# A change to a kernel

A Trainium2 kernel in raw Bass. Each change is traced through the code before it is run; then its result is given, and at the end why.

## The inputs

From the reference program:

~~~python
D_MODEL = 1024
BATCH = 1
SEQ = 512
DEPTH = 1
MLA_HEADS = 8
MLA_NOPE_DIM = 64
MLA_ROPE_DIM = 32
MLA_V_DIM = 64
MLA_Q_RANK = 256
MLA_KV_RANK = 128
MOBA_HEADS = 8
MOBA_HEAD_DIM = 64
MOBA_BLOCK = 256
MOBA_TOPK = 3
MOBA_Q_CHUNK = 32
D_FF = 4 * D_MODEL
ROPE_THETA = 10000.0
NORM_EPS = 1e-6
Q_BLOCK = 128
NEG_INF = -1e30
MLA_WIDTH = MLA_HEADS * MLA_V_DIM
MOBA_WIDTH = MOBA_HEADS * MOBA_HEAD_DIM
MIX_WIDTH = MLA_WIDTH + MOBA_WIDTH
IN_COLS = MLA_Q_RANK + MLA_KV_RANK + MLA_ROPE_DIM + 3 * MOBA_WIDTH
kernel_name = 'hymba_mla_moba_sandwich_layer'
_drawn_inputs = setup_inputs
def setup_inputs(seed: int = 0) -> dict:
    key = jax.random.key(seed)
    ks = jax.random.split(key, 14)
    def nrm(k, shape, scale):
        return jax.random.normal(k, shape, jnp.float32) * scale
    def gain(k, n):
        return 1.0 + 0.05 * jax.random.normal(k, (DEPTH, n), jnp.float32)
    return {
        'x': nrm(ks[0], (BATCH, SEQ, D_MODEL), 1.0),
        'attn_pre_g': gain(ks[1], D_MODEL),
        'w_in': nrm(ks[2], (DEPTH, D_MODEL, IN_COLS), D_MODEL ** -0.5),
        'mla_q_norm_g': gain(ks[3], MLA_Q_RANK),
        'w_mla_q_up': nrm(ks[4], (DEPTH, MLA_Q_RANK, MLA_HEADS * (MLA_NOPE_DIM + MLA_ROPE_DIM)), MLA_Q_RANK ** -0.5),
        'mla_kv_norm_g': gain(ks[5], MLA_KV_RANK),
        'w_mla_kv_up': nrm(ks[6], (DEPTH, MLA_KV_RANK, MLA_HEADS * (MLA_NOPE_DIM + MLA_V_DIM)), MLA_KV_RANK ** -0.5),
        'w_out': nrm(ks[7], (DEPTH, MIX_WIDTH, D_MODEL), MIX_WIDTH ** -0.5),
        'attn_post_g': gain(ks[8], D_MODEL),
        'mlp_pre_g': gain(ks[9], D_MODEL),
        'w_up': nrm(ks[10], (DEPTH, D_MODEL, D_FF), D_MODEL ** -0.5),
        'w_down': nrm(ks[11], (DEPTH, D_FF, D_MODEL), D_FF ** -0.5),
        'mlp_post_g': gain(ks[12], D_MODEL),
    }
def setup_inputs(seed=0):
    import zlib
    import numpy as np
    out = dict(_drawn_inputs(seed))
    spreads = {}
    factors = {}
    for name, (base, spread) in spreads.items():
        noise = np.random.default_rng([zlib.crc32(name.encode()), seed]).standard_normal(out[name].shape)
        drawn = base * np.exp(spread * noise) if base else spread * noise
        out[name] = __import__('jax').numpy.asarray(drawn.astype(out[name].dtype))
    for name, factor in factors.items():
        out[name] = (out[name] * factor).astype(out[name].dtype)
    return out
~~~

## The kernel

This version passes the check below. Parts that the changes do not touch are left out, as marked.

~~~python
from contextlib import ExitStack
import concourse.bass as bass
from concourse import mybir
F32 = mybir.dt.float32
F32R = mybir.dt.float32r
BF16 = mybir.dt.bfloat16
ALU = mybir.AluOpType
ACT = mybir.ActivationFunctionType
AX_X = mybir.AxisListType.X
P = 128
EPS = 1e-6
NEG = -1e30
NOPE, ROPE, VD = 64, 32, 64
HEADS = 8
MOBA_D = 64
TOP = 512
def build(nc, x, attn_pre_g, w_in, mla_q_norm_g, w_mla_q_up, mla_kv_norm_g, w_mla_kv_up, w_out,
          attn_post_g, mlp_pre_g, w_up, w_down, mlp_post_g, rope_table, out):
    S, D = x.shape[1], x.shape[2]
    F = w_up.shape[2]
    QR, KVR = w_mla_q_up.shape[1], w_mla_kv_up.shape[1]
    NT = S // P
    ND = D // P
    NF = F // P
    CA = QR + KVR + ROPE
    HW = HEADS * MOBA_D
    QH = NOPE + ROPE
    CW = 2048
    NH = 2 * HEADS
    SCALE = [float(QH) ** -0.5] * HEADS + [float(MOBA_D) ** -0.5] * HEADS
    assert (S, D, F, NT, CA) == (512, 1024, 4096, 4, 416)
    x_v = x[0].rearrange("(t p) d -> t p d", p=P)
    out_v = out[0].rearrange("(t p) d -> t p d", p=P)
    w_in_v = w_in[0].rearrange("(k p) n -> p k n", p=P)
# ... lines 35 to 38 left out
    IN_CH = [0, 1, 2, 3, 4, 5, 8, 9]
    Q_CH, KV_CH = 6, 7
    OUT_CH = [10, 11, 12, 13]
    UP_CH = 14
    DOWN_CH = UP_CH + NF // 2
    NO = len(OUT_CH)
    GROUP_COLS = [(0, CA), (CA, HW), (CA + HW, HW), (CA + 2 * HW, HW)]
    TRI = NT * (NT + 1) // 2 * P
    with ExitStack() as ctx:
        def sb(name, shape, dt=F32, stack=ctx):
            return stack.enter_context(nc.sbuf_tensor(name, shape, dt))
        def sem(name):
            return ctx.enter_context(nc.semaphore(name))
        uT_hi = sb("uT_hi", [P, ND, S], F32R)
        uT_lo = sb("uT_lo", [P, ND, S], F32R)
        raw = [sb(f"w_raw{i}", [P, CW]) for i in range(2)]
        w_hi = [sb(f"w_hi{i}", [P, CW], F32R) for i in range(2)]
        w_lo = [sb(f"w_lo{i}", [P, CW], F32R) for i in range(2)]
        g_in = sb("g_in", [P, ND])
        g_up = sb("g_up", [P, ND])
        ident = sb("ident", [P, P])
# ... lines 60 to 62 left out
        stat = sb("stat", [P, 6, NT, 4])
# ... lines 64 to 71 left out
        wo_hi = [sb(f"wo_hi{i}", [P, CW], F32R, stack=att) for i in range(2)]
        wo_lo = [sb(f"wo_lo{i}", [P, CW], F32R, stack=att) for i in range(2)]
# ... lines 74 to 76 left out
            x_sb = sb("x_sb", [P, NT, D], stack=start)
# ... lines 78 to 100 left out
        h_sb = sb("h_sb", [P, NT, D])
# ... lines 102 to 104 left out
        post_g = sb("post_g", [P, D])
        un = sb("un", [P, D])
        ps = [ctx.enter_context(nc.psum_tensor(f"bank{b}", [P, TOP], F32)) for b in range(8)]
        x_in = [sem(f"x{t}_in") for t in range(NT)]
        h_in = [sem(f"h{t}_in") for t in range(NT)]
        g_in_in, g_up_in, g_post_in = sem("g_in_in"), sem("g_up_in"), sem("g_post_in")
        tab_in, lat_in = sem("tab_in"), sem("lat_in")
        raw_in = [sem(f"raw{i}_in") for i in range(2)]
        wh_ready = sem("wh_ready")
        w_ready = sem("w_ready")
        wo_hi_ready = sem("wo_hi_ready")
        wo_ready = sem("wo_ready")
        w_used = sem("w_used")
        zeroed, consts = sem("zeroed"), sem("consts")
        sq = sem("sq")
        pool_step = sem("pool_step")
        dve_step = sem("dve_step")
        rstd = sem("rstd")
        uT_full = sem("uT_full")
        uh = sem("uh")
        ul = sem("ul")
        proj = sem("proj")
# ... lines 127 to 133 left out
        qup, qup_c, q_roped = sem("qup"), sem("qup_c"), sem("q_roped")
        v_full, vh, vl = sem("v_full"), sem("vh"), sem("vl")
        qT_full, qh, ql = sem("qT_full"), sem("qh"), sem("ql")
        kT_full, kh, kl = sem("kT_full"), sem("kh"), sem("kl")
# ... lines 138 to 142 left out
        y_s = sem("y_s")
        h_ready = sem("h_ready")
# ... lines 145 to 147 left out
        def p_off(t):
            return P * (t * (t + 1) // 2)
        PT_OFF = [0, TOP, 2 * TOP, 2 * TOP - P]
        def slot(i):
            return i % 2 if i < HEADS else (i // 2) % 2
        def before(i):
            return i - 2 if i <= HEADS else i - 3
        def prepared(i):
            return i < NH and (i < HEADS or i % 2 == 0)
        def preps(i):
            return i + 1 if i < HEADS else HEADS + (i - HEADS) // 2 + 1
        def qk_banks(i):
            return [(0, 1), (2, 3)][i] if i < 2 else (3, 7)
        S_AT = [(0, 0), (1, 0), (0, P), (2, 0)]
        S_ORDER = [3, 1, 0, 2]
        PT_AT = [(3, 0), (4, 0), (5, 0), (4, 3 * P)]
        PT_ORDER = [0, 1, 3, 2]
        PT_COPY = [(3, 0, TOP), (4, TOP, TOP), (5, 2 * TOP, 2 * P)]
        PIECE = 512
        OUT_PIECES = {i: [2 * (i - 8), 2 * (i - 8) + 1] for i in range(8, NH)}
        block = ctx.enter_context(nc.Block())
        @block.sync
        def _(sp):
            def chunk(r, src, n):
                if r - 2 in OUT_CH:
                    sp.wait_ge(wo_ready, OUT_CH.index(r - 2) + 1)
                elif r >= 2:
                    sp.wait_ge(w_ready, r - 1)
                k = src.shape[1]
                dst = raw[r % 2][:, 0:n].rearrange("p (k n) -> p k n", k=k)
                sp.dma_start(dst, src).then_inc(raw_in[r % 2], 16)
            def in_chunk(i):
                g, part = i // 2, i % 2
                c0, n = GROUP_COLS[g]
                chunk(IN_CH[i], w_in_v[:, 4 * part:4 * part + 4, c0:c0 + n], 4 * n)
            sp.dma_start(x_sb[:, 0, :], x_v[0]).then_inc(x_in[0], 16)
            in_chunk(0)
            for t in range(1, NT):
                sp.dma_start(x_sb[:, t, :], x_v[t]).then_inc(x_in[t], 16)
            in_chunk(1)
            sp.dma_start(rope_sb[:, :, :], rope_table.rearrange("(t p) c -> p t c", p=P)).then_inc(tab_in, 16)
            sp.dma_start(lat_g[:, 0:QR], mla_q_norm_g.to_broadcast([P, QR])).then_inc(lat_in, 16)
            sp.dma_start(lat_g[:, QR:], mla_kv_norm_g.to_broadcast([P, KVR])).then_inc(lat_in, 16)
            for i in range(2, 6):
                in_chunk(i)
            sp.dma_start(g_up[:, :], mlp_pre_g[0].rearrange("(k p) -> p k", p=P), allow_slow_non_contiguous=True).then_inc(g_up_in, 16)
            chunk(Q_CH, w_q_v, 2 * HEADS * QH)
            chunk(KV_CH, w_mla_kv_up.rearrange("o p n -> p o n"), HEADS * P)
            in_chunk(6)
            in_chunk(7)
            for i, r in enumerate(OUT_CH):
                chunk(r, w_out_v[:, 2 * i:2 * i + 2, :], CW)
            sp.wait_ge(o_full, NH)
            for t in range(NT):
                sp.dma_start(h_sb[:, t, :], x_v[t]).then_inc(h_in[t], 16)
            sp.dma_start(post_g[:, :], attn_post_g.to_broadcast([P, D])).then_inc(g_post_in, 16)
            for j in range(2):
                chunk(UP_CH + j, w_up_v[:, :, 256 * j:256 * j + 256], CW)
            with sp.Fori(1, NF // 4) as i:
                for j in range(2):
                    sp.wait_ge(w_ready, i * 2 + (UP_CH + j - 1 - NO))
                    sp.dma_start(raw[j][:, :].rearrange("p (k n) -> p k n", k=ND),
                                 w_up_v[:, :, bass.ds(i * 512 + j * 256, 256)]).then_inc(raw_in[j], 16)
            with sp.Fori(0, NF // 4) as i:
                for j in range(2):
                    sp.wait_ge(w_ready, i * 2 + (DOWN_CH + j - 1 - NO))
                    sp.dma_start(raw[j][:, :].rearrange("p (k n) -> p k n", k=2),
                                 w_down_v[:, bass.ds(i * 4 + 2 * j, 2), :]).then_inc(raw_in[j], 16)
            sp.wait_ge(y_s, 2 * NT)
            sp.dma_start(post_g[:, :], mlp_post_g.to_broadcast([P, D])).then_inc(g_post_in, 16)
            for n in range(2 * NT):
                t, c = n // 2, TOP * (n % 2)
                sp.wait_ge(h_ready, 2 * NT + n + 1)
                sp.dma_start(out_v[t][:, c:c + TOP], h_sb[:, t, c:c + TOP]).then_inc(out_done, 16)
            sp.wait_ge(out_done, 16 * 2 * NT)
        @block.gpsimd
        def _(pool):
# ... lines 225 to 235 left out
            def step(ins):
                own[0] += 1
                ins.then_inc(pool_step, 1)
                pool.wait_ge(pool_step, own[0])
            def rms(norm, t, n, n_sq, parts=1, by=None, squared=False):
# ... lines 241 to 248 left out
                if by is not None or squared:
                    step(last)
                    last = nc.gpsimd.tensor_tensor(s[:, 3:4], s[:, 3:4], s[:, 3:4] if squared else by, ALU.mult)
                last.then_inc(rstd, 1)
            for t in range(NT):
                rms(0, t, D, t + 1)
# ... lines 255 to 257 left out
            for n in range(2 * NT):
                t = n % NT
                pool.wait_ge(rope_m, n + 1)
                nc.gpsimd.tensor_tensor((mq_nat, mk_nat)[n // NT][:, t, :], rt1[:, n % 2, :], rt2[:, n % 2, :],
                                        ALU.add).then_inc(roped, 1)
            def out_piece(n):
                per = CW // PIECE
                c, w = n // per, slice(PIECE * (n % per), PIECE * (n % per) + PIECE)
                hi, lo = (w_hi[c], w_lo[c]) if c < 2 else (wo_hi[c - 2], wo_lo[c - 2])
                pool.wait_ge(wo_hi_ready, n + 1)
                last = nc.gpsimd.tensor_tensor(lo[:, w], raw[c % 2][:, w], hi[:, w].bitcast(F32), ALU.subtract)
                if n % per == per - 1:
                    last.then_inc(wo_ready, 1)
            for i in range(NH):
                for n in OUT_PIECES.get(i - 1, []):
                    out_piece(n)
                for n, t in enumerate(S_ORDER):
                    pool.wait_ge(s_ri, 2 * i + (1 if n == 0 else 2))
                    pr = probs[i % 2][:, p_off(t):p_off(t) + P * (t + 1)]
                    nc.gpsimd.tensor_tensor(pr, pr, ri[:, i % 2, t:t + 1].to_broadcast([P, P * (t + 1)]),
                                            ALU.mult).then_inc(s_norm, 1)
            for n in OUT_PIECES[NH - 1]:
                out_piece(n)
# ... lines 281 to 287 left out
        def _(act):
            act.dma_start(g_in[:, :], attn_pre_g[0].rearrange("(k p) -> p k", p=P), allow_slow_non_contiguous=True).then_inc(g_in_in, 16)
            SLOT_LEFT = {2: (w_used, 1), 3: (proj, NT), 4: (w_used, 2), 5: (proj, 2 * NT), 6: (w_used, 3),
                         8: (qup, 2 * NT), 9: (proj, 3 * NT), 10: (w_used, 4), 11: (proj, 4 * NT),
                         12: (kT_full, HEADS), 13: (kT_full, HEADS), 14: (w_used, 5), 15: (w_used, 6)}
            def arrived(r):
                act.wait_ge(raw_in[r % 2], 16 * (r // 2 + 1))
                if r in SLOT_LEFT:
                    act.wait_ge(*SLOT_LEFT[r])
            def hi_part(out, whole, scale=1.0):
                return nc.scalar.activation(out, whole, ACT.Copy, scale=scale)
            def in_hi(i):
                r, n = IN_CH[i], GROUP_COLS[i // 2][1]
                arrived(r)
                for k in range(4):
                    w, kg = slice(n * k, n * k + n), 4 * (i % 2) + k
                    last = hi_part(w_hi[r % 2][:, w], raw[r % 2][:, w], g_in[:, kg:kg + 1])
                last.then_inc(wh_ready, 1)
            squares = [0]
            def square(src, norm, t, col, scale=1.0):
                if squares[0]:
                    act.wait_ge(sq, squares[0])
                squares[0] += 1
                nc.scalar.activation(junk[:, 0:src.shape[1]], src, ACT.Square, scale=scale,
                                     accum_out=stat[:, norm, t, col:col + 1]).then_inc(sq, 1)
            def transposed_hi(n0, t):
                for b in range(2):
                    act.wait_ge(uT_full, n0 + 2 * t + b + 1)
                    hi_part(uT_hi[:, 4 * b:4 * b + 4, P * t:P * t + P],
                            ps[2 * t + b][:, :].rearrange("p (k n) -> p k n", k=4)).then_inc(uh, 1)
            transposed_hi(0, 0)
            act.wait_ge(g_in_in, 16)
            in_hi(0)
            for t in range(1, NT):
                transposed_hi(0, t)
            in_hi(1)
            for t in range(NT):
                act.wait_ge(x_in[t], 16)
                square(x_sb[:, t, :], 0, t, 0)
            in_hi(2)
            for t in range(NT):
                r = stat[:, 0, t, 3:4]
                act.wait_ge(rstd, t + 1)
                act.wait_ge(proj, t + 1)
                square(ps[t][:, 0:QR], 1, t, 0, r)
                square(ps[t][:, QR:QR + KVR], 2, t, 0, r)
                hi_part(kr[:, t, :], ps[t][:, QR + KVR:CA], r).then_inc(kr_c, 1)
            in_hi(3)
            in_hi(4)
            for j in range(3):
                act.wait_ge(cT_full, j + 1)
                hi_part(cT_hi[:, j, :], ps[j][:, :]).then_inc(ch, 1)
            act.wait_ge(krT_full, 1)
            for i in range(2):
                hi_part(kT_hi[i][NOPE:QH, :], ps[3][0:ROPE, :]).then_inc(krh, 1)
            in_hi(5)
            arrived(Q_CH)
            hi_part(w_hi[Q_CH % 2][:, 0:2 * HEADS * QH], raw[Q_CH % 2][:, 0:2 * HEADS * QH]).then_inc(wh_ready, 1)
            arrived(KV_CH)
            hi_part(wkv_hi[:, :], raw[KV_CH % 2][:, 0:HEADS * P]).then_inc(wh_ready, 1)
            for n in range(2 * NT):
                act.wait_ge(qup, n + 1)
                nc.scalar.copy(q_nat[:, n // 2, 4 * QH * (n % 2):4 * QH * (n % 2 + 1)],
                               ps[n][:, 0:4 * QH]).then_inc(qup_c, 1)
                if n == 3:
                    in_hi(6)
            for t in range(NT):
                act.wait_ge(v_full, t + 1)
                hi_part(v_hi[:, 0, t, :], ps[t][:, :]).then_inc(vh, 1)
            in_hi(7)
            def q_part(i):
                if prepared(i):
                    act.wait_ge(qT_full, preps(i))
                    if i >= 2:
                        act.wait_ge(s_full, 3 * (before(i) + 1))
                    rows = QH if i < HEADS else P
                    hi_part(qT_hi[slot(i)][0:rows, :], ps[qk_banks(i)[0]][0:rows, :]).then_inc(qh, 1)
            def k_part(i):
                if prepared(i):
                    act.wait_ge(kT_full, preps(i))
                    rows = NOPE if i < HEADS else P
                    hi_part(kT_hi[slot(i)][0:rows, :], ps[qk_banks(i)[1]][0:rows, :]).then_inc(kh, 1)
            def exps(i):
                if i >= 2:
                    act.wait_ge(pT_full, 3 * (i - 1))
                for j, t in enumerate(S_ORDER):
                    act.wait_ge(s_nb, 2 * i + (1 if j == 0 else 2))
                    b, c = S_AT[t]
                    n = P * (t + 1)
                    nc.scalar.activation(probs[i % 2][:, p_off(t):p_off(t) + n], ps[b][:, c:c + n], ACT.Exp,
                                         bias=nb[:, i % 2, t:t + 1], scale=SCALE[i],
                                         accum_out=rs[:, i % 2, t:t + 1]).then_inc(s_exp, 1)
            def p_part(i):
                if i >= 1:
                    act.wait_ge(o_full, i)
                for n, (b, c, w) in enumerate(PT_COPY):
                    act.wait_ge(pT_full, 3 * i + n + 1)
                    hi_part(pT_hi[:, c:c + w], ps[b][:, 0:w]).then_inc(ph, 1)
            def o_part(i):
                act.wait_ge(o_full, i + 1)
                r0 = VD * (i % 2)
                hi_part(uT_hi[r0:r0 + VD, i // 2, :], ps[6][0:VD, :]).then_inc(oh, 1)
            def out_piece(n):
                per = CW // PIECE
                c, w = n // per, slice(PIECE * (n % per), PIECE * (n % per) + PIECE)
                if n % per == 0:
                    arrived(OUT_CH[c])
                hi = w_hi[OUT_CH[c] % 2] if c < 2 else wo_hi[c - 2]
                hi_part(hi[:, w], raw[OUT_CH[c] % 2][:, w]).then_inc(wo_hi_ready, 1)
            for i in (0, 1):
                q_part(i)
                k_part(i)
            exps(0)
            for t in range(NT):
                act.wait_ge(proj, 3 * NT + t + 1)
                hi_part(v_hi[:, 1, t, :], ps[4 + t][:, :], stat[:, 0, t, 3:4]).then_inc(vh, 1)
            q_part(2)
            for i in range(NH + 1):
# ... lines 406 to 415 left out
            def mlp_hi(j, r, gains=True):
                act.wait_ge(raw_in[j], (r - j) * 8 + 16)
                if gains:
                    for k in range(ND):
                        w = slice(256 * k, 256 * k + 256)
                        last = hi_part(w_hi[j][:, w], raw[j][:, w], g_up[:, k:k + 1])
                else:
                    last = hi_part(w_hi[j][:, :], raw[j][:, :])
                last.then_inc(wh_ready, 1)
# ... lines 425 to 428 left out
            def y_squares(norm, n, t, scale=1.0):
                for b in range(2):
                    act.wait_ge(y_full, 2 * n + b + 1)
                    square(ps[2 * t + b][:, :], norm, t, b, scale)
# ... lines 433 to 439 left out
            def up_step(i, first=False, last=False):
                for j in range(2):
                    if not (first and j == 0):
                        act.wait_ge(up_full, i * 4 + 2 * j)
                        mlp_hi(1 - j, i * 2 + (UP_CH + j + 1), not (last and j == 1))
                    for m in range(2):
                        act.wait_ge(up_full, i * 4 + (2 * j + m + 1))
                        if not (first and j == 0):
                            act.wait_ge(a_ready, i * 4 + (2 * j + m - 1))
                        nc.scalar.activation(relu[:, m, :], ps[2 * j + m][:, :], ACT.Relu).then_inc(relu_c, 1)
# ... lines 450 to 455 left out
            def down_hi(j, c):
                mlp_hi(j, c + DOWN_CH, False)
                hi_part(a_hi[j][:, :, :], act_sb[:, bass.ds(c * 2, 2), :]).then_inc(ah, 1)
# ... lines 459 to 469 left out
        def _(dve):
            own = [0]
            def step(ins):
                own[0] += 1
                ins.then_inc(dve_step, 1)
                dve.wait_ge(dve_step, own[0])
            def lo_part(out, whole, hi):
                return nc.vector.tensor_tensor(out, whole, hi.bitcast(F32), ALU.subtract)
            def lo_scaled(out, whole, scale, hi):
                return nc.vector.scalar_tensor_tensor(out=out, in0=whole, scalar=scale, in1=hi.bitcast(F32),
                                                      op0=ALU.mult, op1=ALU.subtract)
            def in_lo(i):
                r, n = IN_CH[i], GROUP_COLS[i // 2][1]
                dve.wait_ge(wh_ready, r + 1)
                for k in range(4):
                    w, kg = slice(n * k, n * k + n), 4 * (i % 2) + k
                    last = lo_scaled(w_lo[r % 2][:, w], raw[r % 2][:, w], g_in[:, kg:kg + 1], w_hi[r % 2][:, w])
                last.then_inc(w_ready, 1)
            def transposed_lo(n0, t):
                for b in range(2):
                    dve.wait_ge(uh, n0 + 2 * t + b + 1)
                    sl = (slice(None), slice(4 * b, 4 * b + 4), slice(P * t, P * t + P))
                    lo_part(uT_lo[sl], ps[2 * t + b][:, :].rearrange("p (k n) -> p k n", k=4), uT_hi[sl]).then_inc(ul, 1)
            transposed_lo(0, 0)
            in_lo(0)
            for t in range(1, NT):
                transposed_lo(0, t)
            in_lo(1)
            in_lo(2)
            dve.wait_ge(lat_in, 32)
            for t in range(NT):
                dve.wait_ge(kr_c, t + 1)
                for norm, c0, n in ((1, 0, QR), (2, QR, KVR)):
                    dve.wait_ge(rstd, NT + 2 * t + norm)
                    nc.vector.scalar_tensor_tensor(out=cn[:, t, c0:c0 + n], in0=ps[t][:, c0:c0 + n],
                                                   scalar=stat[:, norm, t, 3:4], in1=lat_g[:, c0:c0 + n],
                                                   op0=ALU.mult, op1=ALU.mult).then_inc(cn_ready, 1)
            in_lo(3)
            dve.wait_ge(tab_in, 16)
            cosM, sinM = rope_sb[:, :, 0:32], rope_sb[:, :, 32:96]
            cosL, sinL = rope_sb[:, :, 96:112], rope_sb[:, :, 112:144]
            def pairs(a, d):
                return a.rearrange("p t (s d) -> p t s d", s=2, d=d)
# ... lines 513 to 520 left out
            def rotate(n):
                t, group = n % NT, 1 + n // NT
                r = stat[:, 0, t, 3:4]
                dve.wait_ge(proj, NT * group + t + 1)
                if n >= 2:
                    dve.wait_ge(roped, n - 1)
                src = ps[4 + t][:, :].rearrange("p (h s d) -> p h s d", h=HEADS, s=2)
                o1 = rt1[:, n % 2, :].rearrange("p (g d) -> p g d", d=32)
                o2 = rt2[:, n % 2, :].rearrange("p (h s d) -> p h s d", h=HEADS, s=2)
                def product(o, i, table, g):
                    return nc.vector.scalar_tensor_tensor(out=o, in0=i, scalar=r, op0=ALU.mult, op1=ALU.mult,
                                                          in1=table.unsqueeze(1).to_broadcast([P, g, 32]))
                product(o1, ps[4 + t][:, :].rearrange("p (g d) -> p g d", d=32), cosM[:, t, :], 2 * HEADS)
                for s in range(2):
                    last = product(o2[:, :, s, :], src[:, :, 1 - s, :], sinM[:, t, 32 * s:32 * s + 32], HEADS)
                last.then_inc(rope_m, 1)
# ... lines 537 to 539 left out
            for j in range(3):
                dve.wait_ge(ch, j + 1)
                lo_part(cT_lo[:, j, :], ps[j][:, :], cT_hi[:, j, :]).then_inc(cl, 1)
            dve.wait_ge(krh, 2)
            for i in range(2):
                lo_part(kT_lo[i][NOPE:QH, :], ps[3][0:ROPE, :], kT_hi[i][NOPE:QH, :]).then_inc(krl, 1)
            in_lo(5)
            dve.wait_ge(wh_ready, Q_CH + 1)
            w = slice(0, 2 * HEADS * QH)
            lo_part(w_lo[Q_CH % 2][:, w], raw[Q_CH % 2][:, w], w_hi[Q_CH % 2][:, w]).then_inc(w_ready, 1)
            dve.wait_ge(wh_ready, KV_CH + 1)
            lo_part(wkv_lo[:, :], raw[KV_CH % 2][:, 0:HEADS * P], wkv_hi[:, :]).then_inc(w_ready, 1)
            for t in range(NT):
                rotate(NT + t)
            dve.wait_ge(roped, 2 * NT)
            for t in range(NT):
                dve.wait_ge(qup_c, 2 * t + 2)
                q4 = q_nat[:, t, :].rearrange("p (h c) -> p h c", c=QH)[:, :, NOPE:QH].rearrange("p h (s d) -> p h s d", s=2)
# ... lines 558 to 564 left out
                                                   ALU.mult)
                step(last)
                nc.vector.tensor_tensor(q4, m1, m2, ALU.add).then_inc(q_roped, 1)
                if t == 1:
                    in_lo(6)
            for t in range(NT):
                dve.wait_ge(vh, t + 1)
                lo_part(v_lo[:, 0, t, :], ps[t][:, :], v_hi[:, 0, t, :]).then_inc(vl, 1)
            in_lo(7)
            def maxes(i, tiles):
                for t in tiles:
                    n = S_ORDER.index(t)
                    b, c = S_AT[t]
                    dve.wait_ge(s_full, 3 * i + min(n + 1, 3))
                    last = nc.vector.reduce_max(mx[:, i % 2, t:t + 1], ps[b][:, c:c + P * (t + 1)], AX_X)
                    if n in (0, 3):
                        step(last)
                        w = slice(t, t + 1) if n == 0 else slice(0, 3)
                        nc.vector.tensor_scalar(nb[:, i % 2, w], mx[:, i % 2, w], -SCALE[i], None,
                                                ALU.mult).then_inc(s_nb, 1)
            def inverse_sums(i, n):
                dve.wait_ge(s_exp, NT * i + (1, NT)[n])
                if i >= 2:
                    dve.wait_ge(s_norm, NT * (i - 1))
                w = (slice(3, 4), slice(0, 3))[n]
                nc.vector.reciprocal(ri[:, i % 2, w], rs[:, i % 2, w]).then_inc(s_ri, 1)
            def q_part(i):
                if prepared(i):
                    dve.wait_ge(qh, preps(i))
                    rows = QH if i < HEADS else P
                    s = slot(i)
                    lo_part(qT_lo[s][0:rows, :], ps[qk_banks(i)[0]][0:rows, :], qT_hi[s][0:rows, :]).then_inc(ql, 1)
            def k_part(i):
                if prepared(i):
                    dve.wait_ge(kh, preps(i))
                    rows = NOPE if i < HEADS else P
                    s = slot(i)
                    lo_part(kT_lo[s][0:rows, :], ps[qk_banks(i)[1]][0:rows, :], kT_hi[s][0:rows, :]).then_inc(kl, 1)
            def p_part(i):
                for n, (b, c, w) in enumerate(PT_COPY):
                    dve.wait_ge(ph, 3 * i + n + 1)
                    lo_part(pT_lo[:, c:c + w], ps[b][:, 0:w], pT_hi[:, c:c + w]).then_inc(pl, 1)
            def o_part(i):
                dve.wait_ge(oh, i + 1)
                r0 = VD * (i % 2)
                lo_part(uT_lo[r0:r0 + VD, i // 2, :], ps[6][0:VD, :], uT_hi[r0:r0 + VD, i // 2, :]).then_inc(ol, 1)
# ... lines 611 to 633 left out
            def mlp_lo(j, r, gains=True):
                dve.wait_ge(wh_ready, r + (1 - NO))
                if gains:
                    for k in range(ND):
                        w = slice(256 * k, 256 * k + 256)
                        last = lo_scaled(w_lo[j][:, w], raw[j][:, w], g_up[:, k:k + 1], w_hi[j][:, w])
                else:
                    last = lo_part(w_lo[j][:, :], raw[j][:, :], w_hi[j][:, :])
                last.then_inc(w_ready, 1)
            for j in range(2):
                mlp_lo(j, UP_CH + j)
            halves = [0]
            def scaled(norm, t, n_rstd, n_g):
                dve.wait_ge(g_post_in, n_g)
                dve.wait_ge(rstd, n_rstd)
                for b in range(2):
                    w = slice(TOP * b, TOP * b + TOP)
                    if halves[0] >= 2:
                        dve.wait_ge(h_ready, halves[0] - 1)
                    halves[0] += 1
                    nc.vector.scalar_tensor_tensor(out=un[:, w], in0=ps[2 * t + b][:, :], scalar=stat[:, norm, t, 3:4],
                                                   in1=post_g[:, w], op0=ALU.mult, op1=ALU.mult).then_inc(y_s, 1)
                    dve.wait_ge(y_s, halves[0])
                    nc.vector.tensor_tensor(h_sb[:, t, w], h_sb[:, t, w], un[:, w], ALU.add).then_inc(h_ready, 1)
            for t in range(NT):
                dve.wait_ge(h_in[t], 16)
                scaled(3, t, 3 * NT + t + 1, 16)
                if t >= 1:
                    transposed_lo(2 * NT, t - 1)
            transposed_lo(2 * NT, NT - 1)
            def up_step(i, first=False, last=False):
                for j in range(2):
                    if not (first and j == 0):
                        mlp_lo(1 - j, i * 2 + (UP_CH + j + 1), not (last and j == 1))
                    for m in range(2):
                        dve.wait_ge(relu_c, i * 4 + (2 * j + m + 1))
                        nc.vector.tensor_tensor(act_sb[:, bass.ds(i * 4 + (2 * j + m), 1), :], relu[:, m:m + 1, :],
                                                relu[:, m:m + 1, :], ALU.mult).then_inc(a_ready, 1)
            def down_a(j, c):
                dve.wait_ge(ah, c + 1)
                lo_part(a_lo[j][:, :, :], act_sb[:, bass.ds(c * 2, 2), :], a_hi[j][:, :, :]).then_inc(al, 1)
            up_step(0, first=True)
            down_a(0, 0)
# ... lines 677 to 679 left out
            def down_lo(j, c):
                mlp_lo(j, c + DOWN_CH, False)
                down_a(j, c)
            down_lo(1, 1)
            with dve.Fori(1, NF // 4) as i:
                for j in range(2):
                    down_lo(j, i * 2 + j)
            for t in range(NT):
                scaled(5, t, 5 * NT + t + 1, 32)
        @block.tensor
        def _(pe):
            def mm3(out, lh, ll, rh, rl, start, stop):
                nc.tensor.matmul(out, lh, rh, start=start, stop=False)
                nc.tensor.matmul(out, lh, rl, start=False, stop=False)
                return nc.tensor.matmul(out, ll, rh, start=False, stop=stop)
            def transposes(src, t):
                for k in range(ND):
                    last = nc.tensor.transpose(ps[2 * t + k // 4][:, P * (k % 4):P * (k % 4) + P],
                                               src[:, t, P * k:P * k + P], ident[:, :])
                    if k % 4 == 3:
                        last.then_inc(uT_full, 1)
            def group(g, before_tile):
                n = GROUP_COLS[g][1]
                for part in range(2):
                    r = IN_CH[2 * g + part]
                    for t in range(NT):
                        before_tile(part, t)
                        if t == 0:
                            pe.wait_ge(w_ready, r + 1)
                        tok = slice(P * t, P * t + P)
                        for k in range(4):
                            w = slice(n * k, n * k + n)
                            last = mm3(ps[4 * (g > 0) + t][:, 0:n], uT_hi[:, 4 * part + k, tok], uT_lo[:, 4 * part + k, tok],
                                       w_hi[r % 2][:, w], w_lo[r % 2][:, w], part == 0 and k == 0, part == 1 and k == 3)
                        if part == 1:
                            last.then_inc(proj, 1)
                    if part == 0:
                        last.then_inc(w_used, 1)
            def input_tile(t):
                pe.wait_ge(x_in[t], 16)
                transposes(x_sb, t)
            def before_latents(part, t):
                if part == 0:
                    if t == 0:
                        input_tile(0)
                    if t + 1 < NT:
                        input_tile(t + 1)
                    pe.wait_ge(ul, 2 * t + 2)
            pe.wait_ge(consts, 3)
            group(0, before_latents)
            group(1, lambda part, t: None)
# ... lines 731 to 738 left out
            last.then_inc(krT_full, 1)
            group(2, lambda part, t: part == 0 and pe.wait_ge(rope_m, t + 1))
            pe.wait_ge(w_ready, Q_CH + 1)
            pe.wait_ge(cl, 3)
            pe.wait_ge(krl, 2)
# ... lines 744 to 776 left out
            def k_prep(i):
                if prepared(i):
                    b = qk_banks(i)[1]
                    if i == 2:
                        pe.wait_ge(vl, 2 * NT)
                    elif i > 2:
                        pe.wait_ge(kl, preps(i) - 1)
                    if i < HEADS:
                        w = slice(P * i, P * i + P)
                        last = mm3(ps[b][:, :], wkv_hi[:, w], wkv_lo[:, w], cT_hi[:, 2, :], cT_lo[:, 2, :], True, True)
                    else:
                        c0 = MOBA_D * (i - HEADS)
                        for t in range(NT):
                            last = nc.tensor.transpose(ps[b][:, P * t:P * t + P], mk_nat[:, t, c0:c0 + P], ident[:, :])
                    last.then_inc(kT_full, 1)
# ... lines 792 to 806 left out
            def before_values(part, t):
                if part == 0:
                    pe.wait_ge(qup_c, NT + t + 1)
                elif t == 0:
                    for i in (0, 1):
                        q_prep(i)
                        k_prep(i)
                elif t == 2:
                    scores(0)
# ... lines 816 to 830 left out
            def weighted(i):
                pe.wait_ge(pl, 3 * (i + 1))
                if i >= 1:
                    pe.wait_ge(ol, i)
                g, vc = i // HEADS, slice(VD * (i % HEADS), VD * (i % HEADS) + VD)
                for k in range(NT):
                    w = slice(PT_OFF[k], PT_OFF[k] + P * (NT - k))
                    out_k, stop = ps[6][:, P * k:TOP], k == NT - 1
                    last = mm3(out_k[0:VD], v_hi[:, g, k, vc], v_lo[:, g, k, vc], pT_hi[:, w], pT_lo[:, w], k == 0, stop)
                last.then_inc(o_full, 1)
# ... lines 841 to 850 left out
                k_prep(i + 3)
            def out_rows(t, b, c, kk):
                tok, k = slice(P * t, P * t + P), 2 * c + kk
                hi, lo = (w_hi[c], w_lo[c]) if c < 2 else (wo_hi[c - 2], wo_lo[c - 2])
                w = slice(D * kk + TOP * b, D * kk + TOP * b + TOP)
                return mm3(ps[2 * t + b][:, :], uT_hi[:, k, tok], uT_lo[:, k, tok], hi[:, w], lo[:, w], k == 0, k == ND - 1)
            for c in range(2):
                pe.wait_ge(wo_ready, c + 1)
                for t in range(NT):
                    if c == 0 and t == NT - 1:
                        pe.wait_ge(ol, NH)
                    for kk in range(2):
                        for b in range(2):
                            last = out_rows(t, b, c, kk)
                last.then_inc(w_used, 1)
            pe.wait_ge(wo_ready, NO)
            for t in range(NT):
# ... lines 868 to 875 left out
            def up_block(bank, j, m, tok):
                for k in range(ND):
                    w = slice(256 * k + P * m, 256 * k + P * m + P)
                    last = mm3(ps[bank][:, tok], w_hi[j][:, w], w_lo[j][:, w], uT_hi[:, k, tok], uT_lo[:, k, tok],
                               k == 0, k == ND - 1)
                return last
            A, B = slice(0, 2 * P), slice(2 * P, 4 * P)
# ... lines 883 to 899 left out
            def down_rows(t, b, j, kk, start, stop):
                tok = slice(P * t, P * t + P)
                w = slice(D * kk + TOP * b, D * kk + TOP * b + TOP)
                return mm3(ps[2 * t + b][:, :], a_hi[j][:, kk, tok], a_lo[j][:, kk, tok], w_hi[j][:, w], w_lo[j][:, w],
                           start, stop)
            def down_chunk(j, c, first=False):
                pe.wait_ge(w_ready, c + (DOWN_CH + 1 - NO))
                pe.wait_ge(al, c + 1)
                for t in ((2, 3, 0, 1) if first else range(NT)):
                    if first and t < 2:
                        pe.wait_ge(relu_c, NF - 2 * (1 - t))
                    for kk in range(2):
                        for b in range(2):
                            last = down_rows(t, b, j, kk, first and kk == 0, False)
                last.then_inc(w_used, 1)
# ... lines 915 to 919 left out
            def last_rows(t, j, b):
                for kk in range(2):
                    last = down_rows(t, b, j, kk, False, j == 1 and kk == 1)
                return last
# ... lines 924 to 935 left out
def rope_constants(seq):
    import numpy as np
    cols = []
    for half in (MOBA_D // 2, ROPE // 2):
        inv = (np.float32(1.0) / np.float32(10000.0) ** (np.arange(half, dtype=np.float32) / np.float32(half))).astype(np.float32)
        ang = (np.arange(seq, dtype=np.float32)[:, None] * inv[None, :]).astype(np.float32)
        c, s = np.cos(ang).astype(np.float32), np.sin(ang).astype(np.float32)
        cols += [c, -s, s]
    return np.ascontiguousarray(np.concatenate(cols, axis=1))
NAMES = ["x", "attn_pre_g", "w_in", "mla_q_norm_g", "w_mla_q_up", "mla_kv_norm_g", "w_mla_kv_up", "w_out",
         "attn_post_g", "mlp_pre_g", "w_up", "w_down", "mlp_post_g"]
def kernel(**inputs):
# ... lines 948 to 953 left out
    args = [nc.dram_tensor(f"in_{name}", a.shape, mybir.dt.from_np(a.dtype), kind="ExternalInput").ap()
            for name, a in arrays.items()]
    out = nc.dram_tensor("out", arrays["x"].shape, F32, kind="ExternalOutput").ap()
# ... lines 957 to 960 left out
~~~

## The check

Each version is built for the chip and then run in the instruction-level simulator with its race detector on. The run must end, and the outputs must be finite and agree with the reference within bounds. A version can fail by a data race, a semaphore race, a deadlock, NaN or inf, wrong values, a read of memory that it has not written, or a refusal by the build. The simulator fills memory that was never written with NaN and refuses most reads of bytes that still belong to an earlier tile.

## Change 1, to the kernel above

~~~diff
--- before.py
+++ after.py
@@ -42,6 +42,8 @@
     UP_CH = 14
     DOWN_CH = UP_CH + NF // 2
     NO = len(OUT_CH)
+    def w_slot(r):
+        return 1 - r % 2 if KV_CH < r < UP_CH else r % 2
     GROUP_COLS = [(0, CA), (CA, HW), (CA + HW, HW), (CA + 2 * HW, HW)]
     TRI = NT * (NT + 1) // 2 * P
     with ExitStack() as ctx:
@@ -105,11 +107,13 @@
         post_g = sb("post_g", [P, D])
         un = sb("un", [P, D])
         ps = [ctx.enter_context(nc.psum_tensor(f"bank{b}", [P, TOP], F32)) for b in range(8)]
-        x_in = [sem(f"x{t}_in") for t in range(NT)]
+        x_in = [[sem(f"x{t}{b}_in") for b in "lr"] for t in range(NT)]
         h_in = [sem(f"h{t}_in") for t in range(NT)]
         g_in_in, g_up_in, g_post_in = sem("g_in_in"), sem("g_up_in"), sem("g_post_in")
         tab_in, lat_in = sem("tab_in"), sem("lat_in")
         raw_in = [sem(f"raw{i}_in") for i in range(2)]
+        first_in = sem("first_in")
+        first_h, first_ready = sem("first_h"), sem("first_ready")
         wh_ready = sem("wh_ready")
         w_ready = sem("w_ready")
         wo_hi_ready = sem("wo_hi_ready")
@@ -180,11 +184,19 @@
                 g, part = i // 2, i % 2
                 c0, n = GROUP_COLS[g]
                 chunk(IN_CH[i], w_in_v[:, 4 * part:4 * part + 4, c0:c0 + n], 4 * n)
-            sp.dma_start(x_sb[:, 0, :], x_v[0]).then_inc(x_in[0], 16)
-            in_chunk(0)
+            def x_half(t, b):
+                w = slice(TOP * b, TOP * b + TOP)
+                sp.dma_start(x_sb[:, t, w], x_v[t][:, w]).then_inc(x_in[t][b], 16)
+            x_half(0, 0)
+            for i, n in ((0, first_in), (1, raw_in[0])):
+                sp.dma_start(raw[0][:, 2 * CA * i:2 * CA * (i + 1)].rearrange("p (k n) -> p k n", k=2),
+                             w_in_v[:, 2 * i:2 * i + 2, 0:CA]).then_inc(n, 16)
             for t in range(1, NT):
-                sp.dma_start(x_sb[:, t, :], x_v[t]).then_inc(x_in[t], 16)
+                x_half(t, 0)
+            x_half(0, 1)
             in_chunk(1)
+            for t in range(1, NT):
+                x_half(t, 1)
             sp.dma_start(rope_sb[:, :, :], rope_table.rearrange("(t p) c -> p t c", p=P)).then_inc(tab_in, 16)
             sp.dma_start(lat_g[:, 0:QR], mla_q_norm_g.to_broadcast([P, QR])).then_inc(lat_in, 16)
             sp.dma_start(lat_g[:, QR:], mla_kv_norm_g.to_broadcast([P, KVR])).then_inc(lat_in, 16)
@@ -263,7 +275,8 @@
             def out_piece(n):
                 per = CW // PIECE
                 c, w = n // per, slice(PIECE * (n % per), PIECE * (n % per) + PIECE)
-                hi, lo = (w_hi[c], w_lo[c]) if c < 2 else (wo_hi[c - 2], wo_lo[c - 2])
+                s = w_slot(OUT_CH[c])
+                hi, lo = (w_hi[s], w_lo[s]) if c < 2 else (wo_hi[c - 2], wo_lo[c - 2])
                 pool.wait_ge(wo_hi_ready, n + 1)
                 last = nc.gpsimd.tensor_tensor(lo[:, w], raw[c % 2][:, w], hi[:, w].bitcast(F32), ALU.subtract)
                 if n % per == per - 1:
@@ -288,8 +301,8 @@
         def _(act):
             act.dma_start(g_in[:, :], attn_pre_g[0].rearrange("(k p) -> p k", p=P), allow_slow_non_contiguous=True).then_inc(g_in_in, 16)
             SLOT_LEFT = {2: (w_used, 1), 3: (proj, NT), 4: (w_used, 2), 5: (proj, 2 * NT), 6: (w_used, 3),
-                         8: (qup, 2 * NT), 9: (proj, 3 * NT), 10: (w_used, 4), 11: (proj, 4 * NT),
-                         12: (kT_full, HEADS), 13: (kT_full, HEADS), 14: (w_used, 5), 15: (w_used, 6)}
+                         8: (proj, 3 * NT), 9: (qup, 2 * NT), 10: (w_used, 4), 11: (proj, 4 * NT),
+                         12: (kT_full, HEADS), 13: (kT_full, HEADS), 14: (w_used, 6), 15: (w_used, 5)}
             def arrived(r):
                 act.wait_ge(raw_in[r % 2], 16 * (r // 2 + 1))
                 if r in SLOT_LEFT:
@@ -298,10 +311,16 @@
                 return nc.scalar.activation(out, whole, ACT.Copy, scale=scale)
             def in_hi(i):
                 r, n = IN_CH[i], GROUP_COLS[i // 2][1]
-                arrived(r)
+                if i == 0:
+                    act.wait_ge(first_in, 16)
+                else:
+                    arrived(r)
                 for k in range(4):
+                    if i == 0 and k == 2:
+                        last.then_inc(first_h, 1)
+                        arrived(r)
                     w, kg = slice(n * k, n * k + n), 4 * (i % 2) + k
-                    last = hi_part(w_hi[r % 2][:, w], raw[r % 2][:, w], g_in[:, kg:kg + 1])
+                    last = hi_part(w_hi[w_slot(r)][:, w], raw[r % 2][:, w], g_in[:, kg:kg + 1])
                 last.then_inc(wh_ready, 1)
             squares = [0]
             def square(src, norm, t, col, scale=1.0):
@@ -315,14 +334,22 @@
                     act.wait_ge(uT_full, n0 + 2 * t + b + 1)
                     hi_part(uT_hi[:, 4 * b:4 * b + 4, P * t:P * t + P],
                             ps[2 * t + b][:, :].rearrange("p (k n) -> p k n", k=4)).then_inc(uh, 1)
-            transposed_hi(0, 0)
+            def input_hi(t, b):
+                act.wait_ge(uT_full, NT * b + t + 1)
+                hi_part(uT_hi[:, 4 * b:4 * b + 4, P * t:P * t + P],
+                        ps[4 + t][:, :].rearrange("p (k n) -> p k n", k=4)).then_inc(uh, 1)
+            input_hi(0, 0)
             act.wait_ge(g_in_in, 16)
             in_hi(0)
             for t in range(1, NT):
-                transposed_hi(0, t)
+                input_hi(t, 0)
+            input_hi(0, 1)
             in_hi(1)
-            for t in range(NT):
-                act.wait_ge(x_in[t], 16)
+            for t in range(1, NT):
+                input_hi(t, 1)
+            for t in range(NT):
+                for b in range(2):
+                    act.wait_ge(x_in[t][b], 16)
                 square(x_sb[:, t, :], 0, t, 0)
             in_hi(2)
             for t in range(NT):
@@ -349,7 +376,7 @@
                 act.wait_ge(qup, n + 1)
                 nc.scalar.copy(q_nat[:, n // 2, 4 * QH * (n % 2):4 * QH * (n % 2 + 1)],
                                ps[n][:, 0:4 * QH]).then_inc(qup_c, 1)
-                if n == 3:
+                if n == 0:
                     in_hi(6)
             for t in range(NT):
                 act.wait_ge(v_full, t + 1)
@@ -392,7 +419,7 @@
                 c, w = n // per, slice(PIECE * (n % per), PIECE * (n % per) + PIECE)
                 if n % per == 0:
                     arrived(OUT_CH[c])
-                hi = w_hi[OUT_CH[c] % 2] if c < 2 else wo_hi[c - 2]
+                hi = w_hi[w_slot(OUT_CH[c])] if c < 2 else wo_hi[c - 2]
                 hi_part(hi[:, w], raw[OUT_CH[c] % 2][:, w]).then_inc(wo_hi_ready, 1)
             for i in (0, 1):
                 q_part(i)
@@ -480,21 +507,31 @@
                                                       op0=ALU.mult, op1=ALU.subtract)
             def in_lo(i):
                 r, n = IN_CH[i], GROUP_COLS[i // 2][1]
-                dve.wait_ge(wh_ready, r + 1)
+                dve.wait_ge(*((first_h, 1) if i == 0 else (wh_ready, r + 1)))
                 for k in range(4):
+                    if i == 0 and k == 2:
+                        last.then_inc(first_ready, 1)
+                        dve.wait_ge(wh_ready, 1)
                     w, kg = slice(n * k, n * k + n), 4 * (i % 2) + k
-                    last = lo_scaled(w_lo[r % 2][:, w], raw[r % 2][:, w], g_in[:, kg:kg + 1], w_hi[r % 2][:, w])
+                    last = lo_scaled(w_lo[w_slot(r)][:, w], raw[r % 2][:, w], g_in[:, kg:kg + 1], w_hi[w_slot(r)][:, w])
                 last.then_inc(w_ready, 1)
             def transposed_lo(n0, t):
                 for b in range(2):
                     dve.wait_ge(uh, n0 + 2 * t + b + 1)
                     sl = (slice(None), slice(4 * b, 4 * b + 4), slice(P * t, P * t + P))
                     lo_part(uT_lo[sl], ps[2 * t + b][:, :].rearrange("p (k n) -> p k n", k=4), uT_hi[sl]).then_inc(ul, 1)
-            transposed_lo(0, 0)
+            def input_lo(t, b):
+                dve.wait_ge(uh, NT * b + t + 1)
+                sl = (slice(None), slice(4 * b, 4 * b + 4), slice(P * t, P * t + P))
+                lo_part(uT_lo[sl], ps[4 + t][:, :].rearrange("p (k n) -> p k n", k=4), uT_hi[sl]).then_inc(ul, 1)
+            input_lo(0, 0)
             in_lo(0)
             for t in range(1, NT):
-                transposed_lo(0, t)
+                input_lo(t, 0)
+            input_lo(0, 1)
             in_lo(1)
+            for t in range(1, NT):
+                input_lo(t, 1)
             in_lo(2)
             dve.wait_ge(lat_in, 32)
             for t in range(NT):
@@ -551,6 +588,8 @@
             lo_part(wkv_lo[:, :], raw[KV_CH % 2][:, 0:HEADS * P], wkv_hi[:, :]).then_inc(w_ready, 1)
             for t in range(NT):
                 rotate(NT + t)
+                if t == 1:
+                    in_lo(6)
             dve.wait_ge(roped, 2 * NT)
             for t in range(NT):
                 dve.wait_ge(qup_c, 2 * t + 2)
@@ -565,8 +604,6 @@
                                                    ALU.mult)
                 step(last)
                 nc.vector.tensor_tensor(q4, m1, m2, ALU.add).then_inc(q_roped, 1)
-                if t == 1:
-                    in_lo(6)
             for t in range(NT):
                 dve.wait_ge(vh, t + 1)
                 lo_part(v_lo[:, 0, t, :], ps[t][:, :], v_hi[:, 0, t, :]).then_inc(vl, 1)
@@ -643,21 +680,24 @@
             for j in range(2):
                 mlp_lo(j, UP_CH + j)
             halves = [0]
-            def scaled(norm, t, n_rstd, n_g):
+            def scaled(norm, t, n_sq, n_rstd, n_g):
                 dve.wait_ge(g_post_in, n_g)
-                dve.wait_ge(rstd, n_rstd)
                 for b in range(2):
                     w = slice(TOP * b, TOP * b + TOP)
                     if halves[0] >= 2:
                         dve.wait_ge(h_ready, halves[0] - 1)
                     halves[0] += 1
-                    nc.vector.scalar_tensor_tensor(out=un[:, w], in0=ps[2 * t + b][:, :], scalar=stat[:, norm, t, 3:4],
-                                                   in1=post_g[:, w], op0=ALU.mult, op1=ALU.mult).then_inc(y_s, 1)
-                    dve.wait_ge(y_s, halves[0])
-                    nc.vector.tensor_tensor(h_sb[:, t, w], h_sb[:, t, w], un[:, w], ALU.add).then_inc(h_ready, 1)
+                    dve.wait_ge(sq, n_sq + b)
+                    nc.vector.tensor_tensor(un[:, w], ps[2 * t + b][:, :], post_g[:, w], ALU.mult).then_inc(y_s, 1)
+                dve.wait_ge(rstd, n_rstd)
+                for b in range(2):
+                    w = slice(TOP * b, TOP * b + TOP)
+                    dve.wait_ge(y_s, halves[0] - 1 + b)
+                    nc.vector.scalar_tensor_tensor(out=h_sb[:, t, w], in0=un[:, w], scalar=stat[:, norm, t, 3:4],
+                                                   in1=h_sb[:, t, w], op0=ALU.mult, op1=ALU.add).then_inc(h_ready, 1)
             for t in range(NT):
                 dve.wait_ge(h_in[t], 16)
-                scaled(3, t, 3 * NT + t + 1, 16)
+                scaled(3, t, 3 * NT + 2 * t + 1, 3 * NT + t + 1, 16)
                 if t >= 1:
                     transposed_lo(2 * NT, t - 1)
             transposed_lo(2 * NT, NT - 1)
@@ -685,7 +725,7 @@
                 for j in range(2):
                     down_lo(j, i * 2 + j)
             for t in range(NT):
-                scaled(5, t, 5 * NT + t + 1, 32)
+                scaled(5, t, 6 * NT + 2 * t + 1, 5 * NT + t + 1, 32)
         @block.tensor
         def _(pe):
             def mm3(out, lh, ll, rh, rl, start, stop):
@@ -705,26 +745,33 @@
                     for t in range(NT):
                         before_tile(part, t)
                         if t == 0:
-                            pe.wait_ge(w_ready, r + 1)
+                            pe.wait_ge(*((first_ready, 1) if r == 0 else (w_ready, r + 1)))
                         tok = slice(P * t, P * t + P)
                         for k in range(4):
+                            if r == 0 and t == 0 and k == 2:
+                                pe.wait_ge(w_ready, 1)
                             w = slice(n * k, n * k + n)
                             last = mm3(ps[4 * (g > 0) + t][:, 0:n], uT_hi[:, 4 * part + k, tok], uT_lo[:, 4 * part + k, tok],
-                                       w_hi[r % 2][:, w], w_lo[r % 2][:, w], part == 0 and k == 0, part == 1 and k == 3)
+                                       w_hi[w_slot(r)][:, w], w_lo[w_slot(r)][:, w], part == 0 and k == 0, part == 1 and k == 3)
                         if part == 1:
                             last.then_inc(proj, 1)
                     if part == 0:
                         last.then_inc(w_used, 1)
-            def input_tile(t):
-                pe.wait_ge(x_in[t], 16)
-                transposes(x_sb, t)
+            def input_half(t, b):
+                pe.wait_ge(x_in[t][b], 16)
+                if b == 1:
+                    pe.wait_ge(ul, t + 1)
+                for k in range(4):
+                    c = TOP * b + P * k
+                    last = nc.tensor.transpose(ps[4 + t][:, P * k:P * k + P], x_sb[:, t, c:c + P], ident[:, :])
+                last.then_inc(uT_full, 1)
             def before_latents(part, t):
-                if part == 0:
-                    if t == 0:
-                        input_tile(0)
-                    if t + 1 < NT:
-                        input_tile(t + 1)
-                    pe.wait_ge(ul, 2 * t + 2)
+                n = NT * part + t
+                if n == 0:
+                    input_half(0, 0)
+                if n + 1 < 2 * NT:
+                    input_half((t + 1) % NT, (n + 1) // NT)
+                pe.wait_ge(ul, n + 1)
             pe.wait_ge(consts, 3)
             group(0, before_latents)
             group(1, lambda part, t: None)
@@ -851,7 +898,8 @@
                 k_prep(i + 3)
             def out_rows(t, b, c, kk):
                 tok, k = slice(P * t, P * t + P), 2 * c + kk
-                hi, lo = (w_hi[c], w_lo[c]) if c < 2 else (wo_hi[c - 2], wo_lo[c - 2])
+                s = w_slot(OUT_CH[c])
+                hi, lo = (w_hi[s], w_lo[s]) if c < 2 else (wo_hi[c - 2], wo_lo[c - 2])
                 w = slice(D * kk + TOP * b, D * kk + TOP * b + TOP)
                 return mm3(ps[2 * t + b][:, :], uT_hi[:, k, tok], uT_lo[:, k, tok], hi[:, w], lo[:, w], k == 0, k == ND - 1)
             for c in range(2):
~~~

### Trace

1. Hunks in order.
 - `w_slot(r)`: swaps the w_hi/w_lo index for chunks 8 to 13; the raw slot stays `r % 2`.
 - Semaphores: `x_in` becomes [t][half]; `first_in`, `first_h`, `first_ready` are new.
 - SP: x loads in halves, chunk 0 in two DMAs into raw[0].
 - Pool `out_piece`, ACT `out_piece`, PE `out_rows`: take `w_slot`.
 - `SLOT_LEFT`: entries 8/9 and 14/15 exchanged.
 - ACT/DVE `in_hi`/`in_lo`: chunk 0 split after k=1.
 - `input_hi`/`input_lo`/`input_half`: x transposes through ps[4+t], in two rounds.
 - `in_hi(6)` moves to n == 0, `in_lo(6)` into the rotate loop at t == 1.
 - `scaled`: product with post_g first, gated by `sq`, then times rstd plus h.
 - PE `group`: `first_ready`, then `w_ready` 1 at k == 2.

2. Chunk 0. DMA i=0 writes raw[0] columns 0:832 with k rows 0:2 and posts `first_in`; i=1 writes 832:1664 with rows 2:4 and posts `raw_in[0]`. ACT waits `first_in` 16, runs k=0,1 (columns 0:832), then `arrived(0)` waits `raw_in[0]` 16. Each DMA has its own semaphore, so the warning on sharing one in flight (the Trainium skill, DMA: Bandwidth & Descriptors) is met. Does later counting hold? Chunk 2 waits `w_ready` 1, then brings raw_in[0] to 32, and `arrived(2)` asks 16*(1+1)=32. It matches.

3. Lo side: DVE waits `first_h` 1, posted on ACT's k=1 instruction, so its w_hi and raw reads follow both; g_in follows through ACT's `g_in_in`. It then posts `first_ready` on its k=1 and waits `wh_ready` 1 before k=2. PE at r=0, t=0 waits `first_ready`, uses k=0,1, then `pe.wait_ge(w_ready, 1)`. Later tiles run after that. Each half is guarded on all three engines.

4. Input transposes. PE order is n=0: (0,0), (1,0); n=1: (2,0); n=2: (3,0); n=3: (0,1); n=4: (1,1); n=5: (2,1); n=6: (3,1); n=7: none. `uT_full` therefore reaches 4b+t+1 for (t,b), the number `input_hi` waits for; ACT and DVE walk the same order, so `uh` and `ul` match. Each ends at 8, and the later base `2 * NT` stays right.

5. Is ps[4+t] overwritten while read? `input_half(t,1)` waits `ul` t+1: DVE has read (t,0), and DVE itself waited on ACT's `uh`. Group 0 accumulates in ps[0..3], so the transposes touch none of its bits. Group 1 starts on ps[4] after n=7 waited `ul` 8, which covers all second-round reads. No two engines meet in one bank here.

6. Can it lock? ACT: input_hi(0,0), in_hi(0), (1..3,0), (0,1), in_hi(1), (1..3,1). (1,0) needs uT_full 2, issued before PE's first `ul` wait. (2,0) comes after tile 0's matmuls, which need w_ready 1 from DVE's in_lo(0), placed before input_lo(1,0). (0,1) is issued at n=3, behind PE's n=2 wait for `ul` 3, and its own `ul` wait asks 1. At n=4 PE issues (1,1), waits ul 5, given by input_lo(0,1) before in_lo(1), then w_ready 2. ACT's in_hi(1) waits raw_in[1] 16, whose DMA has no wait. The last trip needs ul 8 after input_lo(3,1). No cycle.

7. x_sb lifetime. Second-half transposes now reach into part 1. Could a tensor laid over x_sb be written early? ACT passes uT_full 8 before its first square; DVE passes uh 8 before `in_lo(2)` and cn; Pool's `rms` comes after `sq`. The squares wait both halves. The overlay lines are left out, but the writers named here sit behind all eight transposes.

8. Swapped slots. Chunk 7 goes to wkv, so w[1] was last held by chunk 5 and w[0] by chunk 6. Chunk 8 → slot 1, freed by proj 3*NT (group 2 part 1); chunk 9 → slot 0, freed by qup 2*NT. Chunk 10 → slot 1, after chunk 8: w_used 4. Chunk 11 → slot 0, after chunk 9: proj 4*NT. Up chunk 14 uses w[0], held by 11: w_used 6. Chunk 15 uses w[1], held by 10: w_used 5. Every entry agrees. Where ACT applies 14 and 15 is left out; the entries exist only for such a use.
 Users: Pool reads raw[c % 2] with chunk 10+c in that parity, and hi/lo from `w_slot`; PE likewise. The slots agree.

9. Early `in_hi(6)`. ACT at n=0 has waited qup 1, then needs raw_in[0] 80 (chunks 0,2,4,6,8: five) and proj 12. SP's chunk 8 waits w_ready 7, the Q lo part, done before any qup. wh_ready order is 7, 8, then 9 for chunk 8; in_lo(6) waits 9, and w_ready gets 9 after KV's 8. It writes w[1] while Q up reads w[0].
 DVE runs rotate(4), rotate(5), in_lo(6), rotate(6), rotate(7). Does ACT's n=0 depend on rotate(6)? qup 1 fills ps[0], whereas rotate(6) reads ps[6]. PE's Q-up lines are left out, but the printed waits before them are w_ready 7, cl 3 and krl 2, all earlier on DVE. Nothing printed makes a cycle.

10. `scaled`, norm 3. Squares before it: 4 + 8 = 12, so tile t half b is 12+2t+b+1, equal to n_sq+b. Tile 0: sq 13 then ps[0]; sq 14 then ps[1]. While ACT squares ps[1], DVE reads ps[0]: different banks. Could h squares be interleaved and make the count too small? Those ACT lines are left out; the rstd numbers (norm 3 at 12+t+1, norm 5 from 21) put norm 4 after norm 3, consistent with four norm-4 squares and norm 5 at 6*NT+2t+1 = 25.

11. Reuse inside `scaled`. Tile 1, b=0: halves 2, waits h_ready 1 before overwriting un's left half; b=1: h_ready 2. Afterwards halves = 4 and y_s waits are 3 and 4. Tile 3: h_ready 5, 6; y_s 7, 8. Norm 5's first tile: halves 8, h_ready 7, then y_s 9, 10. All these increments are issued earlier on DVE. SP reloads post_g at y_s 8, after all its readers, and DVE waits g_post_in 32.
 Values: (y·g)·r + h equals the old sum up to rounding. The product has one PSUM input; the fused op is all SBUF at partition 0, written in place element for element. stat is read after the `rstd` wait.

12. y_s now comes before rstd. Does a bank release break? It still follows the ACT square and marks the last read of ps[2t+b]; h_ready still follows the h update. Seven more semaphores are a small growth.

13. Weighing. No fault follows from the printed lines. The riskiest access is DVE's early read of ps[2t+b] beside ACT's squares, closed by `dve.wait_ge(sq, n_sq + b)` provided the left-out square order is as the counts imply. Next is the reuse of ps[4+t], closed by `pe.wait_ge(ul, t + 1)` and ul 8. The forecast is a pass.

Verdict before the run: it passes the check (chance of passing: 88 in 100).

### Result

The version passed the check.

## Why change 1 passed

A near version failed with a semaphore race:

~~~text
SemaphoreRace: PE (I-2219) waits for semaphore $100 x0_in >= 16, which can be met by SP (I-52) (incremented it to 16) and also by SP (I-58) (incremented it to 32): on hardware the wait may pass after either.
~~~

From that version to this one:

~~~diff
--- before.py
+++ after.py
@@ -108,5 +108,5 @@
         un = sb("un", [P, D])
         ps = [ctx.enter_context(nc.psum_tensor(f"bank{b}", [P, TOP], F32)) for b in range(8)]
-        x_in = [sem(f"x{t}_in") for t in range(NT)]
+        x_in = [[sem(f"x{t}{b}_in") for b in "lr"] for t in range(NT)]
         h_in = [sem(f"h{t}_in") for t in range(NT)]
         g_in_in, g_up_in, g_post_in = sem("g_in_in"), sem("g_up_in"), sem("g_post_in")
@@ -187,5 +187,5 @@
             def x_half(t, b):
                 w = slice(TOP * b, TOP * b + TOP)
-                sp.dma_start(x_sb[:, t, w], x_v[t][:, w]).then_inc(x_in[t], 16)
+                sp.dma_start(x_sb[:, t, w], x_v[t][:, w]).then_inc(x_in[t][b], 16)
             x_half(0, 0)
             for i, n in ((0, first_in), (1, raw_in[0])):
@@ -349,5 +349,6 @@
                 input_hi(t, 1)
             for t in range(NT):
-                act.wait_ge(x_in[t], 32)
+                for b in range(2):
+                    act.wait_ge(x_in[t][b], 16)
                 square(x_sb[:, t, :], 0, t, 0)
             in_hi(2)
@@ -758,5 +759,5 @@
                         last.then_inc(w_used, 1)
             def input_half(t, b):
-                pe.wait_ge(x_in[t], 16 * (b + 1))
+                pe.wait_ge(x_in[t][b], 16)
                 if b == 1:
                     pe.wait_ge(ul, t + 1)
~~~

The easiest break was at the split x loads. `x_half(0, 0)` and `x_half(0, 1)` are both issued on SP with no wait between them, while PE's `input_half(0, 0)` needs only the left half.

In the near version both posted to one `x_in[t]`, and PE waited `16 * (b + 1)`. The message names that: PE waits `x0_in >= 16`, which SP I-52 can meet and so can SP I-58. Counting the SP code, these are likely the left and right halves of tile 0: two raw loads and three left halves stand between them. A count of 16 then does not say which half has landed. The Trainium skill, DMA: Bandwidth & Descriptors, gives the same rule: up to 16 engines finish independently, so two DMAs in flight on one semaphore can fill each other's count, and each needs its own where a wait counts only one of them.

The passing version keeps it right with `x_in = [[sem(f"x{t}{b}_in") for b in "lr"] ...]`, `.then_inc(x_in[t][b], 16)` and `pe.wait_ge(x_in[t][b], 16)`. ACT's square reads the whole row and waits for both halves. Chunk 0's two DMAs are separated in the same way, by `first_in` and `raw_in[0]`.

On a chip. No chip run of this version is shown, and a pass in the simulator leaves that open.

The trace in hindsight. Step 2 came nearest: it applied the rule on DMAs in flight that share a semaphore, but only to chunk 0's two loads. The x halves, where the near version failed, were listed in step 1 and touched in step 7 ("The squares wait both halves"). PE's wait on `x_in[t][b]` was never tested, so the main risk was closed only in part.

Steps 7, 8, 9 and 10 leaned on left-out lines: the overlay on x_sb, ACT's use of entries 14 and 15, PE's Q-up, and the order of the norm 3 and norm 4 squares. The pass settles those doubts for the simulator's check.

To carry over. When one DMA is split into parts that a consumer waits for separately, check that each part in flight posts to its own semaphore, and that a reader of the whole waits for every part.
